# A change to a kernel

A Trainium2 kernel in Tile. Each change is traced through the code before it is run; then its result is given, and at the end why.

## The inputs

From the reference program:

~~~python
D_MODEL = 1024
BATCH = 1
SEQ = 256
DEPTH = 2
GRID_W = 64
CTX_LEN = 256
EPS = 1e-6
F32 = jnp.float32
MLA_HEADS = 8
MLA_NOPE = 64
MLA_ROPE = 32
MLA_V = 64
MLA_Q_LORA = 256
MLA_KV_LORA = 128
ROPE_NF = MLA_ROPE // 4
ROPE_BASE = 10000.0
Q_BLOCK = 128
HY_CH = 512
HY_ORDER = 2
HY_BANDS = 16
HY_EMB_DIM = 1 + 2 * HY_BANDS
HY_FILTER_WIDTH = 64
HY_SIN_FREQ = 1.0
HY_DECAY_TARGET = 1e-2
HY_FAST_DECAY = 0.3
HY_SLOW_DECAY = 1.5
HY_MIN_DECAY = math.log(HY_DECAY_TARGET) / HY_SLOW_DECAY
HY_MAX_DECAY = math.log(HY_DECAY_TARGET) / HY_FAST_DECAY
AB_IN = MLA_Q_LORA + MLA_KV_LORA + MLA_ROPE + (HY_ORDER + 1) * HY_CH
AB_OUT = MLA_HEADS * MLA_V + HY_CH
HG_EXPAND = 128
HG_HEADS = D_MODEL // HG_EXPAND
HG_WIDTH = HG_HEADS * HG_EXPAND
HG_CHUNK = 64
FFN_HIDDEN = 2816
N_EVEN = (DEPTH + 1) // 2
N_ODD = DEPTH // 2
kernel_name = 'hybrid_mla_hyena_hgrn2_prefix_dit'
~~~

The reference program's inputs, by name, type and shape:

~~~text
x: float32 [1, 256, 1024]
c: float32 [1, 1024]
ctx: float32 [1, 256, 1024]
c_ctx: float32 [1024]
mod_w: float32 [2, 1024, 6144]
mod_b: float32 [2, 6144]
norm1_g: float32 [2, 1024]
norm2_g: float32 [2, 1024]
ffn_w_up: float32 [2, 1024, 5632]
ffn_conv_w: float32 [2, 3, 5632]
ffn_conv_b: float32 [2, 5632]
ffn_w_down: float32 [2, 2816, 1024]
ab_w_in: float32 [1, 1024, 1952]
mla_q_norm_g: float32 [1, 256]
mla_w_q_b: float32 [1, 256, 768]
mla_kv_norm_g: float32 [1, 128]
mla_w_kv_b: float32 [1, 128, 1024]
hy_conv_w: float32 [1, 3, 1536]
hy_conv_b: float32 [1, 1536]
hy_w1: float32 [1, 33, 64]
hy_b1: float32 [1, 64]
hy_w2: float32 [1, 64, 64]
hy_b2: float32 [1, 64]
hy_w3: float32 [1, 64, 2048]
hy_bias: float32 [1, 2, 512]
ab_w_out: float32 [1, 1024, 1024]
hg_w_in: float32 [1, 1024, 5120]
hg_lb_logits: float32 [2, 2, 1024]
hg_norm_g: float32 [1, 128]
hg_w_out: float32 [1, 1024, 1024]
final_norm_g: float32 [1024]
~~~

## The kernel

This version passes the check below. Parts that the changes do not touch are left out, as marked.

~~~python
import math
from contextlib import ExitStack, contextmanager
import numpy as np
import concourse.bass as bass
import concourse.tile as tile
from concourse import mybir
F32 = mybir.dt.float32
F32R = mybir.dt.float32r
U8 = mybir.dt.uint8
AF = mybir.ActivationFunctionType
ALU = mybir.AluOpType
AX = mybir.AxisListType
PSUM = bass.MemoryType.PSUM
D = 1024
# ... lines 15 to 18 left out
def constants():
# ... lines 20 to 22 left out
    selb = np.zeros((128, 2, 128), np.float32)
    for j in range(4):
        for s in range(2):
            sel[32 * j + s, s] = 1.0
            selb[32 * j + s, s, :] = 1.0
    c["sel"] = sel
    c["selb"] = selb.reshape(128, 256)
    f = np.arange(128) + 0.5
    tp = np.arange(128)
    mats = []
    for par in range(2):
        ang = 2.0 * np.pi * np.outer(2 * tp + par, f) / 512.0
        mats += [np.cos(ang), np.sin(ang)]
    for par in range(2):
        ang = 2.0 * np.pi * np.outer(f, 2 * tp + par) / 512.0
# ... lines 38 to 44 left out
    c["zfeat"] = np.ascontiguousarray(z[order].T)
# ... lines 46 to 62 left out
    c["rope"] = np.concatenate([rc, rs], axis=1)
# ... lines 64 to 71 left out
class Kern:
    def __init__(self, ctx, tc, A, out):
        self.tc, self.nc, self.A, self.out = tc, tc.nc, A, out
        self.ctx = ctx
        P = lambda name, bufs, **k: ctx.enter_context(tc.tile_pool(name=name, bufs=bufs, **k))
        self.const = P("const", 1)
        self.wp = P("wp", 1)
        self.RB, self.HB = 2, 4
    def pool(self, name, side="left"):
        return self.tc.tile_pool(name=name, bufs=1, side=side, reuse_waits="tile")
    def banks(self, name, **n):
        self.nbank = n
        assert sum(n.values()) <= 8
        @contextmanager
        def cm():
            with self.tc.tile_pool(name="ps_" + name, bufs=1, space=PSUM, reuse_waits="tile") as p:
                self.ps = p
                self.nbank = n
                yield p
        return cm()
    def bank(self, tag):
        return self.ps.tile([128, 512], F32, tag=tag, bufs=self.nbank[tag], name=tag)
    def mmps(self):
        return self.bank("mm")
    def tpps(self):
        return self.bank("tp")
# ... lines 98 to 104 left out
    def split_w(self, v):
# ... lines 106 to 112 left out
        nc.vector.tensor_tensor(lv, v, hv.bitcast(F32), op=ALU.subtract)
        return hv, lv
    def mm3(self, ps, l, r, start, stop):
        mm = self.nc.tensor.matmul
        mm(ps, lhsT=l[0], rhs=r[0], start=start, stop=False)
        mm(ps, lhsT=l[0], rhs=r[1], start=False, stop=False)
        mm(ps, lhsT=l[1], rhs=r[0], start=False, stop=stop)
    def rstd(self, pool, ss, n, d, tag):
        nc = self.nc
        r = pool.tile([128, n], F32, tag=tag, bufs=2, name=tag)
        nc.gpsimd.tensor_scalar(r, ss, 1.0 / d, EPS, op0=ALU.mult, op1=ALU.add)
        nc.gpsimd.tensor_tensor(r, r, self.mhalf[:, :n], op=ALU.pow)
        return r
    def gemm_b(self, actf, kbs, tiles, W, wkb0, c0, n, evac, chunk=4):
# ... lines 127 to 141 left out
        for t in tiles:
            evac(t, acc[t])
    def setup(self):
        nc, A, const = self.nc, self.A, self.const
        ld = nc.scalar.dma_start
        self.dq = nc.sync
        ident = const.tile([128, 128], F32, name="ident")
# ... lines 149 to 158 left out
        src = {
# ... lines 160 to 169 left out
        for l in range(2):
            src[f"fcw{l}"] = A["ffn_conv_w"][l, 0:2, :].rearrange("a b -> (a b)")
            src[f"fcw{l}b"] = A["ffn_conv_w"][l, 2, :]
            src[f"fcb{l}"] = A["ffn_conv_b"][l, :]
        self.cols = {}
        col = const.tile([128, 16 + 124 + 4 * 88], F32, name="col")
        self.colt = col
        self._groups = (g, src)
        self._coff = 0
        self.mhalf = const.tile([128, 16], F32, name="mhalf")
        nc.vector.memset(self.mhalf, -0.5)
        self.cs = const.tile([128, 8, 32], F32, name="cs")
        nc.vector.memset(self.cs, 0.0)
        self.sel = const.tile([128, 2], F32, name="sel")
        ld(out=self.sel, in_=A["sel"])
        self.bt = [const.tile([128, 512], F32, name=f"bt{i}") for i in range(2)]
# ... lines 186 to 188 left out
        self.ah = const.tile([128, 8, 512], F32R, name="ah")
        self.al = const.tile([128, 8, 512], F32R, name="al")
        self.modc = const.tile([128, 2, 4, 8, 2], F32, name="modc")
        self.scal = const.tile([128, 2, 2, 8, 2], F32, name="scal")
    def load_cols(self, gi):
        nc = self.nc
        g, src = self._groups
        n = sum(k for _, k in g[gi])
        rows = self.rowp.tile([128, 128], F32, tag="rows", bufs=2, name="rows")
        o = 0
        for name, k in g[gi]:
            self.dq.dma_start(out=rows[o : o + k, :], in_=src[name].rearrange("(r n) -> r n", n=128))
            self.cols[name] = self._coff + o
            o += k
        tp = self.tpps()
        nc.tensor.transpose(tp[:, :n], rows[:n, :], self.ident[:n, :n])
        nc.vector.tensor_copy(self.colt[:, self._coff : self._coff + n], tp[:, :n])
        self._coff += n
    def cv(self, name, i, n=1):
        o = self.cols[name] + i
        return self.colt[:, o : o + n]
    def mod_chunk(self, layer, part, half, G=None, seqs=(0, 1)):
        nc, A = self.nc, self.A
        c0 = part * D + half * 512
        bt = self.bt[self.bti]
        self.bti ^= 1
# ... lines 215 to 221 stand in the diff
            raw = self.modp.tile([128, 2, 512], F32, tag="mraw", bufs=self.MB, name="mraw")
            nc.sync.dma_start(out=raw, in_=W[h * 256 : h * 256 + 256, c0 : c0 + 512].rearrange("(k p) n -> p k n", p=128))
            raws.append(raw)
        for kb in range(8):
            j = kb % 4
            nc.tensor.matmul(ps[32 * j : 32 * j + 32, :], lhsT=self.cs[:, kb, :], rhs=raws[kb // 2][:, kb % 2, :],
                             start=(kb < 4), stop=(kb >= 4), tile_position=(0, 32 * j))
        row = self.modp.tile([128, 512], F32, tag="modrow", bufs=1, name="modrow")
# ... lines 230 to 241 stand in the diff
            dst = self.modc[:, layer, pi, half * 4 : half * 4 + 4, :]
            nc.vector.tensor_copy(dst, pc[:, :8].rearrange("p (a b) -> p a b", b=2))
            if pi in (1, 3):
                gname = "norm1_g" if pi == 1 else "norm2_g"
                gc = self.cv(gname, layer * 8 + half * 4, 4).unsqueeze(2).broadcast_to((128, 4, 2))
                nc.vector.scalar_tensor_tensor(self.scal[:, layer, pi // 2, half * 4 : half * 4 + 4, :], dst, 1.0, gc,
                                               op0=ALU.add, op1=ALU.mult)
    def square(self, pool, ss, t, c):
        sq = pool.tile([128, 512], F32, tag="sq", bufs=2, name="sq")
        self.nc.scalar.activation(sq, self.x[:, t, c * 512 : c * 512 + 512], AF.Square, accum_out=ss[:, c : c + 1])
    def normed(self, pool, ss, t, inplace=False):
        nc = self.nc
        s1 = pool.tile([128, 1], F32, tag="s1", bufs=4, name="s1")
        nc.gpsimd.tensor_tensor(s1, ss[:, 0:1], ss[:, 1:2], op=ALU.add)
        r = self.rstd(pool, s1, 1, D, "rs")
        xn = self.x[:, t, :] if inplace else pool.tile([128, D], F32, tag="xn", bufs=self.XN, name="xn")
        nc.vector.tensor_scalar(xn, self.x[:, t, :], r, None, op0=ALU.mult)
        return xn
    def new_ss(self):
        ss = self.const.tile([128, 2], F32, tag="ss", bufs=8, name="ss")
        return ss
    def modulate(self, pool, xns, s, layer, which, kps=range(4)):
        nc = self.nc
        for kp in kps:
            tp = self.tpps()
            for b in range(2):
                for i in range(2):
                    k = 2 * kp + b
                    nc.tensor.transpose(tp[:, b * 256 + i * 128 : b * 256 + i * 128 + 128],
                                        xns[i][:, k * 128 : k * 128 + 128], self.ident)
            h = pool.tile([128, 2, 256], F32, tag="hm", bufs=2, name="hm")
            for b in range(2):
                k = 2 * kp + b
                nc.scalar.activation(h[:, b, :], tp[:, b * 256 : b * 256 + 256], AF.Identity,
# ... lines 276 to 280 left out
            nc.vector.tensor_tensor(lo, h, hi.bitcast(F32), op=ALU.subtract)
# ... lines 282 to 285 left out
    def resid(self, pool, G, sss=None):
        nc = self.nc
        def mk(c):
            def evac(t, ps):
                tmp = pool.tile([128, 512], F32, tag="rtmp", bufs=2, name="rtmp")
                nc.vector.tensor_tensor(tmp, ps, G[:, t // 2, c * 512 : c * 512 + 512], op=ALU.mult)
                xs = self.x[:, t, c * 512 : c * 512 + 512]
                nc.vector.tensor_tensor(xs, xs, tmp, op=ALU.add)
                if sss is not None:
                    self.square(pool, sss[t], t, c)
            return evac
# ... lines 297 to 299 left out
    def conv3(self, y, ps, nseq, w, b):
        nc = self.nc
        nc.scalar.activation(y, ps, AF.Identity, scale=w[1], bias=b)
        yv = y.rearrange("p (s t) -> p s t", s=nseq)
        pv = ps.rearrange("p (s t) -> p s t", s=nseq)
        nc.vector.scalar_tensor_tensor(yv[:, :, 1:], pv[:, :, : SEQ - 1], w[0], yv[:, :, 1:], op0=ALU.mult, op1=ALU.add)
        nc.vector.scalar_tensor_tensor(yv[:, :, : SEQ - 1], pv[:, :, 1:], w[2], yv[:, :, : SEQ - 1], op0=ALU.mult, op1=ALU.add)
    def ffn(self, pool, layer, nseq, G, fillers, sss):
        nc, A = self.nc, self.A
# ... lines 309 to 316 left out
        for p0, p1 in parts:
            for b0 in range(p0, p1, 2):
# ... lines 319 to 323 left out
                for sp in range(spl):
                    for b in (b0, b0 + 1):
                        o = (b - b0) * 128
                        for kind, r in ((0, rg), (1, rv)):
                            if sp == 0:
# ... lines 329 to 331 left out
                            c = slice(sp * w, sp * w + w)
# ... lines 333 to 335 left out
                        if sp == spl - 1:
# ... lines 337 to 346 left out
                            nc.vector.tensor_tensor(gl[:, b - p0, :], ys[1], gh[:, b - p0, :].bitcast(F32), op=ALU.subtract)
                if fillers:
                    fillers.pop(0)()
            gt = lambda kb, t: (gh[:, kb, t * 128 : t * 128 + 128], gl[:, kb, t * 128 : t * 128 + 128])
            mkres = self.resid(pool, G, sss if p1 == NHB else None)
            for c in range(2):
                self.gemm_b(gt, list(range(p1 - p0)), tiles, Wd, p0, c * 512, 512, mkres(c))
    def sin_reduced(self, pool, out, ps, bias):
        nc = self.nc
        n = ps.shape[1]
        C1, C2, C3 = 6.28125, 0.0019350051879882812, 3.019916e-07
        MAGIC = 12582912.0
        a = pool.tile([64, n], F32, tag="sa", bufs=1, name="sa")
        k = pool.tile([64, n], F32, tag="sk", bufs=1, name="sk")
        nc.vector.tensor_scalar(a, ps, bias, None, op0=ALU.add)
        nc.vector.tensor_scalar(k, a, 1.0 / (2.0 * math.pi), MAGIC, op0=ALU.mult, op1=ALU.add)
        nc.vector.tensor_scalar(k, k, -MAGIC, None, op0=ALU.add)
        for c in (C1, C2, C3):
# ... lines 365 to 371 stand in the diff
        ld(out=z, in_=A["zfeat"])
        w1 = tmp.tile([33, 64], F32, name="hw1")
        ld(out=w1, in_=A["hy_w1"][0])
        w2 = tmp.tile([64, 64], F32, name="hw2")
        ld(out=w2, in_=A["hy_w2"][0])
        b1 = tmp.tile([64, 1], F32, name="hb1")
        ld(out=b1, in_=A["hy_b1"].rearrange("a b -> b a"))
        b2 = tmp.tile([64, 1], F32, name="hb2")
        ld(out=b2, in_=A["hy_b2"].rearrange("a b -> b a"))
        w3 = tmp.tile([64, 2048], F32, name="hw3")
        nc.sync.dma_start(out=w3, in_=A["hy_w3"][0])
        win = tmp.tile([128, 2, 512], F32, name="win")
        nc.sync.dma_start(out=win.rearrange("p a b -> p (a b)"), in_=A["win"])
        self.dft = sp.tile([128, 8, 128], F32, name="dft")
        nc.sync.dma_start(out=self.dft.rearrange("p a b -> p (a b)"), in_=A["dft"])
        a1 = tmp.tile([64, 256], F32, name="a1")
        a2 = tmp.tile([64, 256], F32, name="a2")
        ps = self.tpps()
        nc.tensor.matmul(ps[:64, :256], lhsT=w1, rhs=z, start=True, stop=True)
        self.sin_reduced(tmp, a1, ps[:64, :256], b1)
# ... lines 392 to 398 stand in the diff
                hf = tmp.tile([128, 512], F32, tag="hf", bufs=2, name="hf")
                hb = tmp.tile([128, 512], F32, tag="hb", bufs=1, name="hb")
                for d, h in ((0, hf), (1, hb)):
                    pp = self.mmps()
                    nc.tensor.matmul(pp, lhsT=a2[:, par * 128 : par * 128 + 128],
                                     rhs=w3[:, (2 * o + d) * 512 : (2 * o + d + 1) * 512], start=True, stop=True)
                    nc.vector.tensor_tensor(h, pp, win[:, par, :], op=ALU.mult)
                if par == 0:
                    dd = tmp.tile([1, 512], F32, tag="dd", bufs=1, name="dd")
                    ld(out=dd, in_=A["hy_bias"][0, o : o + 1, :])
                    nc.vector.memset(hb[0:1, :], 0.0)
                    nc.vector.tensor_tensor(hf[0:1, :], hf[0:1, :], dd, op=ALU.add)
                p = tmp.tile([128, 512], F32, tag="hp", bufs=2, name="hp")
                m = tmp.tile([128, 512], F32, tag="hmn", bufs=2, name="hmn")
                nc.vector.tensor_tensor(p, hf, hb, op=ALU.add)
                nc.gpsimd.tensor_tensor(m, hf, hb, op=ALU.subtract)
                pm.append((p, m))
            for ri in range(2):
                E, O = self.mmps(), self.mmps()
                nc.tensor.matmul(E, lhsT=self.dft[:, ri, :], rhs=pm[0][ri], start=True, stop=True)
# ... lines 419 to 426 stand in the diff
        for par in range(2):
            tp = self.tpps()
            for cb in range(4):
                sv = src[:, cb, s * 256 : s * 256 + 256].rearrange("p (t two) -> p two t", two=2)[:, par, :]
                nc.tensor.transpose(tp[:, cb * 128 : cb * 128 + 128], sv, self.ident)
            u = pool.tile([128, 512], F32, tag="ut", bufs=2, name="ut")
            nc.scalar.copy(u, tp)
            ut.append(u)
        AM = []
        for ri in range(2):
            E, O = self.bank("sc"), self.bank("sc")
            nc.tensor.matmul(E, lhsT=self.dft[:, ri, :], rhs=ut[0], start=True, stop=True)
            nc.tensor.matmul(O, lhsT=self.dft[:, 2 + ri, :], rhs=ut[1], start=True, stop=True)
            es = pool.tile([128, 512], F32, tag="ues", bufs=1, name="ues")
            nc.scalar.copy(es, E)
            a = pool.tile([128, 512], F32, tag=f"ua{ri}", bufs=1, name="ua")
            m = pool.tile([128, 512], F32, tag=f"um{ri}", bufs=1, name="um")
# ... lines 444 to 455 stand in the diff
            eng.tensor_tensor(t1, ar, br, op=ALU.mult)
            eng.tensor_tensor(t2, as_, bs, op=ALU.mult)
            eng.tensor_tensor(t1, t1, t2, op=ALU.subtract)
            eng.tensor_tensor(ar, ar, bs, op=ALU.mult)
            eng.tensor_tensor(as_, as_, br, op=ALU.mult)
            eng.tensor_tensor(t2, ar, as_, op=ALU.add)
# ... lines 462 to 469 stand in the diff
        for cp in range(2):
            ps = self.mmps()
            pv = ps.rearrange("p (c r t) -> p c r t", c=2, r=2)
            for c in range(2):
                cb = 2 * cp + c
                for par in range(2):
                    for ri in range(2):
                        nc.tensor.matmul(pv[:, c, par, :], lhsT=te[ri][par][:, cb * 128 : cb * 128 + 128],
                                         rhs=self.dft[:, 4 + 2 * par + ri, :], start=(ri == 0), stop=(ri == 1))
                evac(cb, pv[:, c, :, :])
    def rope(self, pool, v):
        nc = self.nc
        sh = pool.tile([96, 256], F32, tag="rsh", bufs=1, name="rsh")[64:96, :]
        nc.vector.stream_shuffle(sh, v, [i ^ 8 for i in range(32)])
        nc.vector.tensor_tensor(sh, sh, self.rope_t[64:96, 1, :], op=ALU.mult)
        nc.vector.tensor_tensor(v, v, self.rope_t[64:96, 0, :], op=ALU.mult)
        nc.vector.tensor_tensor(v, v, sh, op=ALU.add)
    def tok(self, t):
        return slice(t * 128, t * 128 + 128)
    def mla_first(self, mp, pool, filler):
        nc, A = self.nc, self.A
# ... lines 491 to 493 left out
        def evac(t, ps):
# ... lines 495 to 499 left out
        self.gemm_b(self.act_t, list(range(8)), [0, 1, 2, 3], A["ab_w_in"][0], 0, 0, 416, evac)
# ... lines 501 to 506 left out
        self.zh = mp.tile([128, 3, 512], F32R, name="zh")
        self.zl = mp.tile([128, 3, 512], F32R, name="zl")
        for b in range(3):
            tp = self.tpps()
            for t in range(4):
                nc.tensor.transpose(tp[:, self.tok(t)], zq[t][:, b * 128 : b * 128 + 128], self.ident)
            tmp = pool.tile([128, 512], F32, tag="ztmp", bufs=1, name="ztmp")
            g = self.cv("mla_q_norm_g", b) if b < 2 else self.cv("mla_kv_norm_g", 0)
            nc.scalar.mul(tmp, tp, g)
            nc.vector.tensor_copy(self.zh[:, b, :], tmp)
            nc.vector.tensor_tensor(self.zl[:, b, :], tmp, self.zh[:, b, :].bitcast(F32), op=ALU.subtract)
        tp = self.tpps()
        for t in range(4):
            nc.tensor.transpose(tp[:96, self.tok(t)], zq[t][:, 320:416], self.ident)
        self.kt = [mp.tile([96, 512], F32, name=f"kt{i}") for i in range(3)]
        kr = self.kt[0][64:96, :]
        nc.scalar.copy(kr, tp[64:96, :])
        self.rope(pool, kr[:, 0:256])
# ... lines 525 to 528 left out
        ov = self.const.tile([128, 2, 4, 512], F32, tag="xo", bufs=1, name="ov")
# ... lines 530 to 536 left out
    def head_weights(self, pool, hp):
        nc, A = self.nc, self.A
        raw = pool.tile([128, 640], F32, tag="hraw", bufs=1, name="hraw")
        nc.sync.dma_start(out=raw[:, :384].rearrange("p (k n) -> p k n", k=2),
                          in_=A["mla_w_q_b"][0][:, hp * 192 : hp * 192 + 192].rearrange("(k p) n -> p k n", p=128))
        nc.sync.dma_start(out=raw[:, 384:], in_=A["mla_w_kv_b"][0][:, hp * 256 : hp * 256 + 256])
# ... lines 543 to 545 left out
        nc.vector.tensor_tensor(l, raw, h.bitcast(F32), op=ALU.subtract)
        self.hw = (h, l)
    def mla_head(self, pool, h):
        nc = self.nc
        if h % 2 == 0:
            self.head_weights(pool, h // 2)
        ps = self.mmps()
        qbh, qbl = [w[:, :384].rearrange("p (k n) -> p k n", k=2) for w in self.hw]
        kvh, kvl = [w[:, 384:] for w in self.hw]
        for k in range(2):
            c = slice((h % 2) * 96, (h % 2) * 96 + 96)
            self.mm3(ps[:96, :], (qbh[:, k, c], qbl[:, k, c]), (self.zh[:, k, :], self.zl[:, k, :]), k == 0, k == 1)
        q = pool.tile([96, 512], F32, tag="q", bufs=3, name="q")
        nc.scalar.mul(q, ps[:96, :], 1.0 / math.sqrt(96.0))
        self.rope(pool, q[64:96, 0:256])
        ps = self.mmps()
        c = slice((h % 2) * 128, (h % 2) * 128 + 128)
        self.mm3(ps, (kvh[:, c], kvl[:, c]), (self.zh[:, 2, :], self.zl[:, 2, :]), True, True)
        k = self.kt[h % 3]
        nc.scalar.copy(k[:64, :], ps[:64, :])
        sums = pool.tile([128, 4], F32, tag="sums", bufs=2, name="sums")
        po = None
        pts = []
        for t in range(4):
            c0, n = (0, 512) if t < 2 else (256, 256)
            sc = self.bank("sc")
            nc.tensor.matmul(sc[:, :n], lhsT=q[:, self.tok(t)], rhs=k[:, c0 : c0 + n], start=True, stop=True)
            nm = pool.tile([128, 1], F32, tag="nm", bufs=4, name="nm")
            nc.vector.tensor_reduce(nm, sc[:, :n], axis=AX.X, op=ALU.max, negate=True)
            p = pool.tile([128, 512], F32, tag="p", bufs=3, name="p")
            nc.scalar.activation(p[:, :n], sc[:, :n], AF.Exp, bias=nm, accum_out=sums[:, t : t + 1])
            tp = self.tpps()
            for j in range(n // 128):
                nc.tensor.transpose(tp[:, j * 128 : j * 128 + 128], p[:, j * 128 : j * 128 + 128], self.ident)
            pt = pool.tile([128, 512], F32, tag="pt", bufs=3, name="pt")
            nc.vector.tensor_copy(pt[:, :n], tp[:, :n])
            if po is None:
                po = self.bank("po")
            for j in range(n // 128):
                nc.tensor.matmul(po[:, t * 64 : t * 64 + 64], lhsT=pt[:, j * 128 : j * 128 + 128],
                                 rhs=self.v[:, c0 // 128 + j, h * 64 : h * 64 + 64],
                                 start=(j == 0), stop=(j == n // 128 - 1))
        ri = pool.tile([128, 4], F32, tag="ri", bufs=2, name="ri")
        nc.vector.reciprocal(ri, sums)
        nc.vector.tensor_tensor(self.o[:, :, h * 64 : h * 64 + 64], po[:, :256].rearrange("p (t c) -> p t c", t=4),
                                ri.unsqueeze(2).broadcast_to((128, 4, 64)), op=ALU.mult)
    def mla_out(self):
        nc = self.nc
        for b in range(4):
            tp = self.tpps()
            for t in range(4):
                nc.tensor.transpose(tp[:, self.tok(t)], self.o[:, t, b * 128 : b * 128 + 128], self.ident)
            nc.scalar.copy(self.ah[:, b, :], tp)
            nc.vector.tensor_tensor(self.al[:, b, :], tp, self.ah[:, b, :].bitcast(F32), op=ALU.subtract)
    def hy_proj(self, vx, c):
        nc, A = self.nc, self.A
        raw = self.load_raw(A["ab_w_in"][0], 0, 8, 416 + c * 256, 256)
        for i in range(2):
            b = 2 * c + i
            h, l = self.split_w(raw[:, :, i * 128 : i * 128 + 128])
            ps = self.mmps()
            for k in range(8):
                self.mm3(ps, (h[:, k, :], l[:, k, :]), (self.ah[:, k, :], self.al[:, k, :]), k == 0, k == 7)
            self.conv3(vx[b // 4][:, b % 4, :], ps, 2, [self.cv("hy_conv_w", tap * 12 + b) for tap in range(3)],
                       self.cv("hy_conv_b", b))
    def load_x(self):
        self.x = self.const.tile([128, 4, D], F32, tag="xo", bufs=1, name="x")
        for s, name in ((0, "x"), (1, "ctx")):
            self.nc.sync.dma_start(out=self.x[:, 2 * s : 2 * s + 2, :],
                                   in_=self.A[name][0].rearrange("(t p) d -> p t d", p=128))
    def layer0(self):
# ... lines 617 to 633 stand in the diff
                        for part in (0, 1):
                            self.mod_chunk(0, part, half)
                        if half == 0:
                            self.load_x()
                            sss = [self.new_ss() for _ in range(4)]
                            for t in range(4):
                                for c in range(2):
                                    self.square(np_, sss[t], t, c)
# ... lines 642 to 675 stand in the diff
                        nc.vector.tensor_tensor(x2, pv, x2, op=ALU.mult)
                        if cb % 2 == 1:
                            z = vx[2][:, cb - 1 : cb + 1, s * 256 : s * 256 + 256]
                            hi = self.ah[:, 3 + cb : 5 + cb, s * 256 : s * 256 + 256]
                            lo = self.al[:, 3 + cb : 5 + cb, s * 256 : s * 256 + 256]
# ... lines 681 to 692 stand in the diff
                    self.mod_chunk(0, *f, G=G)
                mk = self.resid(hp, G)
                for c in range(2):
                    self.gemm_half(0, A["ab_w_out"][0], c, mk(c))
                sss = [self.new_ss() for _ in range(4)]
# ... lines 698 to 704 stand in the diff
                self.modp, self.MB = fp, 4
                G = fp.tile([128, 2, D], F32, name="G2")
                fl = [lambda h=h: self.mod_chunk(0, 5, h, G=G) for h in range(2)]
                for part in (0, 1, 3, 4):
                    for h in range(2):
                        fl.append(lambda p=part, h=h: self.mod_chunk(1, p, h))
                self.sss = [self.new_ss() for _ in range(4)]
                self.ffn(fp, 0, 2, G, fl, self.sss)
                assert not fl
    def gemm_half(self, kb0, W, c, evac):
        raw = self.load_raw(W, kb0, 4, c * 512, 512)
        w = [self.split_w(raw[:, s : s + 2, :]) for s in (0, 2)]
        for t in range(4):
            ps = self.mmps()
            for k in range(4):
                h, l = w[k // 2]
                self.mm3(ps, self.act_t(kb0 + k, t), (h[:, k % 2, :], l[:, k % 2, :]), k == 0, k == 3)
            evac(t, ps)
# ... lines 723 to 727 left out
    def lower_bounds(self, pool):
# ... lines 729 to 732 left out
        self.lb = self.const.tile([128, 16], F32, name="lb")
        self.omlb = self.const.tile([128, 16], F32, name="omlb")
        nc.vector.tensor_tensor(m, lg[:, 0, :], lg[:, 1, :], op=ALU.max)
        for d in range(2):
            nc.vector.tensor_tensor(e[:, d, :], lg[:, d, :], m, op=ALU.subtract)
        nc.scalar.activation(e, e, AF.Exp)
        nc.vector.tensor_tensor(m, e[:, 0, :], e[:, 1, :], op=ALU.add)
# ... lines 740 to 742 left out
        nc.vector.tensor_tensor(self.lb, e[:, 0, :], e[:, 1, :], op=ALU.add)
        nc.vector.tensor_tensor(self.lb, self.lb, e[:, 0, :], op=ALU.subtract)
        nc.vector.tensor_scalar(self.omlb, self.lb, -1.0, 1.0, op0=ALU.mult, op1=ALU.add)
    def gla_proj(self, pool, hp):
        nc, A = self.nc, self.A
        W = A["hg_w_in"][0]
        pq = self.mmps()
        raw = self.load_raw(W, 0, 8, hp * 256, 256)
# ... lines 751 to 760 left out
        K = pool.tile([128, 2, 2, 512], F32, tag="gK", bufs=2, name="gK")
        for d in range(2):
            raw = self.load_raw(W, 0, 8, (1 + d) * D + hp * 256, 256)
            for i in range(2):
# ... lines 765 to 768 left out
                hd = 2 * hp + i
                lb, om = self.lb[:, d * 8 + hd : d * 8 + hd + 1], self.omlb[:, d * 8 + hd : d * 8 + hd + 1]
                fv, kv = F[:, d, i, :], K[:, d, i, :]
                nc.scalar.activation(fv, ps, AF.Sigmoid)
                nc.scalar.activation(kv, ps, AF.Sigmoid, scale=-1.0)
                nc.vector.tensor_scalar(fv, fv, om, lb, op0=ALU.mult, op1=ALU.add)
                nc.vector.tensor_scalar(kv, kv, om, None, op0=ALU.mult)
        return q, F, K
    def gla_chain(self, pool, q, F, K):
# ... lines 778 to 782 left out
        nc.gpsimd.tensor_tensor(ks, K[:, 0, :, 0:256], K[:, 1, :, 0:256], op=ALU.add)
        att = pool.tile([128, 4, 128], F32, tag="gatt", bufs=1, name="gatt")
        pd = self.bank("ga")
# ... lines 786 to 790 left out
        Kf, Qf = K[:, 0, 0, 0:1], Q[:, 0, 0, 0:1]
# ... lines 792 to 798 left out
        for lv in range(8):
            b = 1 << lv
            Tf, tstep = Ts[lv]
            if lv < 7:
                pa = self.bank("ga")
# ... lines 804 to 814 left out
            else:
                px = self.bank("ga")
                for i in range(2):
                    nc.tensor.matmul(px[:, self.tok(2 * i)], lhsT=K[:, 0, i, 0:128], rhs=Q[:, 1, i, 128:256], start=True, stop=True)
                    nc.tensor.matmul(px[:, self.tok(2 * i + 1)], lhsT=K[:, 1, i, 128:256], rhs=Q[:, 0, i, 0:128], start=True, stop=True)
                X = pool.tile([128, 4, 128], F32, tag="gX", bufs=1, name="gX")
                nc.scalar.copy(X.rearrange("p a b -> p (a b)"), px)
            if lv < 7:
                kd, ko, to = [[2 * b, 512 // b], [1, b]], 0, 0
                td = [[2, 512 // b], [0, b]]
            else:
                kd, ko, to = [[512, 2], [1, b]], 256, 2
                td = [[4, 2], [0, b]]
            for d in range(2):
                kv = self.fap(Kf, d * 1024 + ko + (0 if d == 0 else b), kd)
                tv = self.fap(Tf, d * tstep + to + (1 if d == 0 else 0), td)
# ... lines 831 to 837 left out
        return att, X, Q, K
    def gla_out(self, pool, hp, att, X, Q, K):
        nc = self.nc
        S = pool.tile([128, 4, 128], F32, tag="gS", bufs=1, name="gS")
        pS = self.bank("ga")
        for i in range(2):
            tp = self.tpps()
            for d in range(2):
                for t in range(2):
                    nc.tensor.transpose(tp[:, self.tok(2 * d + t)], K[:, d, i, 256 + t * 128 : 384 + t * 128], self.ident)
            kt = pool.tile([128, 4, 128], F32, tag="gkt", bufs=2, name="gkt")
            nc.scalar.copy(kt.rearrange("p a b -> p (a b)"), tp)
            hd = 2 * hp + i
# ... lines 851 to 855 left out
        po = self.bank("ga")
        for i in range(2):
            hd = 2 * hp + i
            vc = slice(hd * 128, hd * 128 + 128)
            for t in range(2):
                j = 2 * i + t
                o = po[:, self.tok(j)]
                mm = nc.tensor.matmul
                mm(o, lhsT=att[:, j, :], rhs=self.vi[:, t, vc], start=True, stop=False)
                mm(o, lhsT=X[:, 2 * i + 1 - t, :], rhs=self.vi[:, 1 - t, vc], start=False, stop=False)
                mm(o, lhsT=Q[:, 1, i, self.tok(t)], rhs=S[:, 2 * i, :], start=False, stop=False)
                mm(o, lhsT=Q[:, 0, i, self.tok(t)], rhs=S[:, 2 * i + 1, :], start=False, stop=True)
# ... lines 868 to 870 left out
        nc.scalar.copy(os_.rearrange("p a b -> p (a b)"), po)
        nc.gpsimd.tensor_tensor(sq, os_, os_, op=ALU.mult)
        nc.vector.tensor_reduce(ss, sq, axis=AX.X, op=ALU.add)
        r = self.rstd(pool, ss, 4, 128, "gr")
        nc.vector.tensor_tensor(os_, os_, r.unsqueeze(2).broadcast_to((128, 4, 128)), op=ALU.mult)
        tp = self.tpps()
        for j in range(4):
            nc.tensor.transpose(tp[:, self.tok(j)], os_[:, j, :], self.ident)
        nc.scalar.mul(self.oT[:, 2 * hp : 2 * hp + 2, :], tp.rearrange("p (a b) -> p a b", a=2), self.cv("hg_norm_g", 0))
    def layer1(self):
        nc, A = self.nc, self.A
        W = A["hg_w_in"][0]
        with self.banks("hg", mm=4, ga=2, tp=2):
            with self.pool("n3") as np_:
                self.norm_mod(np_, self.sss, (0, 1), 1, 0)
            with self.pool("hg") as hg:
# ... lines 887 to 891 left out
                self.vi = hg.tile([128, 4, D], F32, name="vi")
                self.oT = hg.tile([128, 8, 256], F32, name="oT")
                def values(c):
                    def evac(t, ps):
                        nc.scalar.copy(self.vi[:, t, c * 512 : c * 512 + 512], ps)
                    self.gemm_b(self.act_t, list(range(8)), [0, 1, 2, 3], W, 0, 3 * D + c * 512, 512, evac)
                def gate(c):
                    raw = self.load_raw(W, 0, 8, 4 * D + c * 256, 256)
# ... lines 900 to 909 left out
                def gated(c, sg):
                    sv = sg.rearrange("p (a b) -> p a b", a=2)
                    nc.vector.tensor_tensor(sv, sv, self.oT[:, 2 * c : 2 * c + 2, :], op=ALU.mult)
                    hi, lo = self.ah[:, 2 * c : 2 * c + 2, 256:512], self.al[:, 2 * c : 2 * c + 2, 256:512]
                    nc.scalar.copy(hi, sv)
                    nc.vector.tensor_tensor(lo, sv, hi.bitcast(F32), op=ALU.subtract)
                with self.pool("gla") as gp:
                    pr = self.gla_proj(gp, 0)
                    for hp in range(4):
                        ch = self.gla_chain(gp, *pr)
                        if hp == 0:
                            for c in range(2):
                                values(c)
                        if hp < 3:
                            pr = self.gla_proj(gp, hp + 1)
                        else:
                            sgs = [gate(c) for c in range(4)]
# ... lines 927 to 933 stand in the diff
                for h in range(2):
                    self.mod_chunk(1, 2, h, G=G, seqs=(0,))
                sss = [self.new_ss() for _ in range(2)]
                mk = self.resid(hg, G, sss)
                for c in range(2):
                    self.gemm_b(lambda kb, t: self.act_t(kb, t + 2), list(range(8)), [0, 1], A["hg_w_out"][0], 0, c * 512, 512, mk(c))
                self.norm_mod(hg, sss, (0,), 1, 1)
            with self.pool("ffn1") as fp:
                self.modp, self.MB = fp, 4
                G = fp.tile([128, 1, D], F32, name="G4")
                fg = fp.tile([128, D], F32, name="fg")
                nc.scalar.dma_start(out=fg, in_=A["final_norm_g"].partition_broadcast(128))
                fl = [lambda h=h: self.mod_chunk(1, 5, h, G=G, seqs=(0,)) for h in range(2)]
                sss = [self.new_ss() for _ in range(2)]
                self.ffn(fp, 1, 1, G, fl, sss)
                for t in range(2):
                    s1 = fp.tile([128, 1], F32, tag="s1", bufs=2, name="s1")
                    nc.gpsimd.tensor_tensor(s1, sss[t][:, 0:1], sss[t][:, 1:2], op=ALU.add)
                    r = self.rstd(fp, s1, 1, D, "rs")
                    for c in range(2):
                        xs = self.x[:, t, c * 512 : c * 512 + 512]
                        nc.vector.scalar_tensor_tensor(xs, xs, r, fg[:, c * 512 : c * 512 + 512], op0=ALU.mult, op1=ALU.mult)
# ... lines 956 to 961 stand in the diff
def build(tc, A, out):
    with ExitStack() as ctx:
        Kern(ctx, tc, A, out).run()
_INS = ["x", "c", "ctx", "c_ctx", "mod_w", "mod_b", "norm1_g", "norm2_g", "ffn_w_up", "ffn_conv_w", "ffn_conv_b",
        "ffn_w_down", "ab_w_in", "mla_q_norm_g", "mla_w_q_b", "mla_kv_norm_g", "mla_w_kv_b", "hy_conv_w", "hy_conv_b",
        "hy_w1", "hy_b1", "hy_w2", "hy_b2", "hy_w3", "hy_bias", "ab_w_out", "hg_w_in", "hg_lb_logits", "hg_norm_g",
        "hg_w_out", "final_norm_g"]
def kernel(**inputs):
    import concourse.bacc as _bacc
    from concourse.bass_utils import run_bass_kernel_spmd as _run
    nc = _bacc.Bacc("TRN2", target_bir_lowering=False, num_devices=1)
    arrays, A = {}, {}
    src = {n: np.ascontiguousarray(inputs[n]) for n in _INS}
    src.update(constants())
    for name, a in src.items():
        arrays[f"in_{name}_dram"] = a
        A[name] = nc.dram_tensor(f"in_{name}_dram", a.shape, mybir.dt.from_np(a.dtype), kind="ExternalInput").ap()
    out = nc.dram_tensor("out_0_dram", (SEQ, D), F32, kind="ExternalOutput").ap()
# ... lines 980 to 982 left out
    return r.results[0]["out_0_dram"].reshape(1, SEQ, D)
~~~

## The check

Each version is built for the chip and then run in the instruction-level simulator with its race detector on. The run must end, and the outputs must be finite and agree with the reference within bounds. A version can fail by a data race, a semaphore race, a deadlock, NaN or inf, wrong values, a read of memory that it has not written, or a refusal by the build. The simulator fills memory that was never written with NaN and refuses most reads of bytes that still belong to an earlier tile. Tile gives a tile its slot at its first write; tiles of one tag take their slots in the order in which the code first writes them, while other ready work may be reordered; a deadlock over slots is found when the kernel is built.

## Change 1, to the kernel above

~~~diff
--- before.py
+++ after.py
@@ -215,7 +215,7 @@
         bsrc = A["mod_b"][layer : layer + 1, c0 : c0 + 512]
         nc.scalar.dma_start(out=bt[0:1, :], in_=bsrc)
         nc.scalar.dma_start(out=bt[1:2, :], in_=bsrc)
-        ps = self.bank("md")
+        ps = self.bank("sc")
         W = A["mod_w"][layer]
         raws = []
         for h in range(4):
@@ -230,12 +230,12 @@
         nc.vector.tensor_tensor(row, ps, bt, op=ALU.add)
         if part in (2, 5):
             for s in seqs:
-                pg = self.bank("md")
+                pg = self.bank("sc")
                 nc.tensor.matmul(pg, lhsT=self.selb[:, s, :], rhs=row, start=True, stop=True)
                 nc.scalar.copy(G[:, s, half * 512 : half * 512 + 512], pg)
         else:
             pi = {0: 0, 1: 1, 3: 2, 4: 3}[part]
-            pc = self.bank("md")
+            pc = self.bank("sc")
             for b in range(4):
                 nc.tensor.matmul(pc[:, 2 * b : 2 * b + 2], lhsT=row[:, b * 128 : b * 128 + 128], rhs=self.sel,
                                  start=True, stop=True)
@@ -365,7 +365,7 @@
             nc.vector.scalar_tensor_tensor(a, k, -c, a, op0=ALU.mult, op1=ALU.add)
         nc.vector.tensor_scalar(a, a, 3.1415925, -3.1415925, op0=ALU.min, op1=ALU.max)
         nc.scalar.activation(out, a, AF.Sin)
-    def hyena_spec(self, sp, tmp):
+    def hyena_spec(self, sp, kps, tmp):
         nc, A = self.nc, self.A
         ld = self.dq.dma_start
         z = tmp.tile([33, 256], F32, name="zf")
@@ -392,7 +392,7 @@
         ps = self.tpps()
         nc.tensor.matmul(ps[:64, :256], lhsT=w2, rhs=a1, start=True, stop=True)
         self.sin_reduced(tmp, a2, ps[:64, :256], b2)
-        self.K = sp.tile([128, 2, 4, 512], F32, name="kspec")
+        self.K = [kps[o].tile([128, 4, 512], F32, name=f"kspec{o}") for o in range(2)]
         for o in range(2):
             pm = []
             for par in range(2):
@@ -419,8 +419,8 @@
                 nc.tensor.matmul(O, lhsT=self.dft[:, 2 + ri, :], rhs=pm[1][ri], start=True, stop=True)
                 es = tmp.tile([128, 512], F32, tag="es", bufs=1, name="es")
                 nc.scalar.copy(es, E)
-                nc.vector.tensor_tensor(self.K[:, o, ri, :], es, O, op=ALU.add)
-                nc.vector.tensor_tensor(self.K[:, o, 2 + ri, :], es, O, op=ALU.subtract)
+                nc.vector.tensor_tensor(self.K[o][:, ri, :], es, O, op=ALU.add)
+                nc.vector.tensor_tensor(self.K[o][:, 2 + ri, :], es, O, op=ALU.subtract)
     def long_conv(self, pool, src, s, o, evac):
         nc = self.nc
         ut = []
@@ -444,12 +444,11 @@
             nc.vector.tensor_tensor(a, es, O, op=ALU.add)
             nc.vector.tensor_tensor(m, es, O, op=ALU.subtract)
             AM.append((a, m))
-        T = {}
         K = self.K
         SD = []
         for x in range(2):
             ar, as_ = AM[0][x], AM[1][x]
-            br, bs = K[:, o, 2 * x, :], K[:, o, 2 * x + 1, :]
+            br, bs = K[o][:, 2 * x, :], K[o][:, 2 * x + 1, :]
             eng = nc.vector if x == 0 else nc.gpsimd
             t1 = pool.tile([128, 512], F32, tag=f"t1{x}", bufs=1, name="t1")
             t2 = pool.tile([128, 512], F32, tag=f"t2{x}", bufs=1, name="t2")
@@ -462,8 +461,7 @@
             SD.append((t1, t2))
         te = []
         for ri in range(2):
-            e = pool.tile([128, 512], F32, tag=f"te{ri}", bufs=1, name="te")
-            od = pool.tile([128, 512], F32, tag=f"to{ri}", bufs=1, name="to")
+            e, od = AM[ri]
             nc.vector.tensor_tensor(e, SD[0][ri], SD[1][ri], op=ALU.add)
             nc.vector.tensor_tensor(od, SD[0][ri], SD[1][ri], op=ALU.subtract)
             te.append((e, od))
@@ -617,17 +615,17 @@
         nc, A, tc = self.nc, self.A, self.tc
         with ExitStack() as lc:
             sp = lc.enter_context(self.pool("hysp"))
-            with self.banks("start", mm=4, tp=2, md=2):
-                sctx = ExitStack()
-                s2 = sctx.enter_context(self.pool("spec"))
-                with self.pool("n1") as np_, self.pool("start") as st:
+            with self.banks("start", mm=4, tp=2, sc=2):
+                rctx = ExitStack()
+                k0 = rctx.enter_context(self.pool("k0", "right"))
+                with self.pool("spec", "right") as s2, self.pool("n1", "right") as np_, self.pool("start", "right") as st:
                     self.modp, self.MB = st, 8
                     self.rowp = s2
                     self.load_cols(0)
                     nc.scalar.activation(self.cs[:, :, 0], self.cv("c", 0, 8), AF.Silu)
                     nc.scalar.activation(self.cs[:, :, 1], self.cv("c_ctx", 0, 8), AF.Silu)
                     self.dq = nc.scalar
-                    self.hyena_spec(sp, s2)
+                    self.hyena_spec(sp, (k0, sp), s2)
                     self.dq = nc.gpsimd
                     self.load_cols(1)
                     for half in range(2):
@@ -642,34 +640,46 @@
                             xns = [self.normed(np_, sss[t], t, True) for t in range(4)]
                         for s in range(2):
                             self.modulate(np_, xns[2 * s : 2 * s + 2], s, 0, 0, kps=(2 * half, 2 * half + 1))
-                sctx.close()
                 vxp = lc.enter_context(self.pool("vx"))
-                vx = [vxp.tile([128, 4, 512], F32, name=f"vx{i}") for i in range(3)]
+                vx = [None] + [vxp.tile([128, 4, 512], F32, name=f"vx{i}") for i in (1, 2)]
                 mctx = ExitStack()
-                mp = mctx.enter_context(self.pool("mla", "right"))
-                with self.pool("mla1", "right") as m1:
-                    self.rope_t = sp.tile([96, 2, 256], F32, name="rope_t")
-                    self.dq.dma_start(out=self.rope_t[64:96].rearrange("p a b -> p (a b)"), in_=A["rope"])
-                    self.rowp = m1
-                    self.mla_first(mp, m1, lambda: self.hy_proj(vx, 0))
-                    self.selb = self.const.tile([128, 2, 128], F32, name="selb")
-                    self.dq.dma_start(out=self.selb.rearrange("p a b -> p (a b)"), in_=A["selb"])
-                    for gi in range(2, 6):
-                        self.load_cols(gi)
-            with self.banks("attn", mm=3, sc=2, tp=2, po=1):
-                with self.pool("mla2") as m2:
-                    for h in range(8):
-                        if 1 <= h < 6:
-                            self.hy_proj(vx, h)
-                        self.mla_head(m2, h)
-                self.mla_out()
-                mctx.close()
-            with self.banks("conv", mm=2, sc=3, tp=2, md=1), self.pool("hyc") as hp:
+                mp = mctx.enter_context(self.pool("mla"))
+                hp = rctx.enter_context(self.pool("hyc1", "right"))
+                m1 = rctx.enter_context(self.pool("mla1", "right"))
+                vx[0] = hp.tile([128, 4, 512], F32, name="vx0")
+                self.rope_t = sp.tile([96, 2, 256], F32, name="rope_t")
+                self.dq.dma_start(out=self.rope_t[64:96].rearrange("p a b -> p (a b)"), in_=A["rope"])
+                self.rowp = m1
                 def ev1(s):
                     def f(cb, pv):
                         x1 = vx[1][:, cb, s * 256 : s * 256 + 256].rearrange("p (t two) -> p two t", two=2)
                         nc.vector.tensor_tensor(x1, pv, x1, op=ALU.mult)
                     return f
+                self.mla_first(mp, m1, lambda: [self.hy_proj(vx, c) for c in (0, 1)])
+                self.selb = self.const.tile([128, 2, 128], F32, name="selb")
+                self.dq.dma_start(out=self.selb.rearrange("p a b -> p (a b)"), in_=A["selb"])
+                for gi in range(2, 6):
+                    self.load_cols(gi)
+                self.hy_proj(vx, 2)
+                self.long_conv(hp, vx[0], 0, 0, ev1(0))
+                self.hy_proj(vx, 3)
+                self.long_conv(hp, vx[0], 1, 0, ev1(1))
+                rctx.close()
+            g1p = lc.enter_context(self.pool("g1", "right"))
+            G = g1p.tile([128, 2, D], F32, name="G1")
+            self.modp, self.MB = g1p, 2
+            with self.banks("attn", mm=3, sc=2, tp=2, po=1):
+                fill = [(2, 0), (2, 1), (3, 0), (3, 1), (4, 0), (4, 1)]
+                with self.pool("mla2") as m2:
+                    for h in range(8):
+                        if h in self.HYH:
+                            self.hy_proj(vx, self.HYH[h])
+                        self.mla_head(m2, h)
+                        if h in self.MODH:
+                            self.mod_chunk(0, *fill.pop(0), G=G)
+                self.mla_out()
+                mctx.close()
+            with self.banks("conv", mm=3, sc=3, tp=2), self.pool("hyc") as hp:
                 def ev2(s):
                     def f(cb, pv):
                         x2 = vx[2][:, cb, s * 256 : s * 256 + 256].rearrange("p (t two) -> p two t", two=2)
@@ -681,12 +691,7 @@
                             nc.scalar.copy(hi, z)
                             nc.gpsimd.tensor_tensor(lo, z, hi.bitcast(F32), op=ALU.subtract)
                     return f
-                self.modp, self.MB = hp, 2
                 self.load_x()
-                G = hp.tile([128, 2, D], F32, name="G1")
-                fill = [(2, 0), (2, 1), (3, 0), (3, 1), (4, 0), (4, 1)]
-                for s in range(2):
-                    self.long_conv(hp, vx[0], s, 0, ev1(s))
                 for s in range(2):
                     self.long_conv(hp, vx[1], s, 1, ev2(s))
                 for f in fill:
@@ -698,7 +703,7 @@
                 mk = self.resid(hp, G, sss)
                 for c in range(2):
                     self.gemm_half(4, A["ab_w_out"][0], c, mk(c))
-        with self.banks("ffn0", mm=5, tp=2, md=1):
+        with self.banks("ffn0", mm=5, tp=2, sc=1):
             with self.pool("n2") as np_:
                 self.norm_mod(np_, sss, (0, 1), 0, 1)
             with self.pool("ffn0") as fp:
@@ -927,7 +932,7 @@
                         self.gla_out(gp, hp, *ch)
                 for c in range(4):
                     gated(c, sgs[c])
-        with self.banks("hgo", mm=5, tp=2, md=1):
+        with self.banks("hgo", mm=5, tp=2, sc=1):
             with self.pool("hgo") as hg:
                 self.modp, self.MB = hg, 4
                 G = hg.tile([128, 1, D], F32, name="G3")
@@ -956,6 +961,7 @@
                         nc.sync.dma_start(out=self.out[t * 128 : t * 128 + 128, c * 512 : c * 512 + 512], in_=xs)
     def run(self):
         self.XN = 4
+        self.HYH, self.MODH = {1: 4, 4: 5}, (0, 2, 3, 5, 6, 7)
         self.setup()
         self.layer0()
         self.layer1()
~~~

### Trace

1. Hunks in order.
- `mod_chunk`: the three PSUM tiles move from tag "md" to "sc".
- `hyena_spec`: takes `kps`; `K` splits into `kspec0` (pool `k0`, right) and `kspec1` (`sp`), each [128,4,512].
- K writes and `long_conv` reads are re-indexed as `K[o][:, ...]`; the unused `T` goes.
- `long_conv`: `e, od` reuse `AM[ri]` in place of tags te/to.
- `layer0`: start banks become mm=4, tp=2, sc=2; pools move to the right side; `vx[0]` moves to `hyc1`; the o=0 convolutions move into the start scope; G1 and `modp` move to `g1`; `mod_chunk` calls enter the head loop; conv banks become mm=3, sc=3, tp=2.
- ffn0 and hgo banks: md=1 becomes sc=1.
- `run`: `HYH={1:4, 4:5}`, `MODH=(0,2,3,5,6,7)`.

2. Bank counts. start 4+2+2=8, attn 3+2+2+1=8, conv 3+3+2=8, ffn0 and hgo 5+2+1=8. Every scope that calls `mod_chunk` or `long_conv` has "sc". The "hg" scope lacks it, and no printed line there asks for it.

3. Can "sc" deadlock? With sc=1, `ps` is read once by `row = ps + bt`, and `pg`/`pc` matmuls read `row` in SBUF, so the slot is free first. With sc=2 in start, `long_conv` takes E and O together. For ri=0, `es` copies E, and `a`, `m` read O. For ri=1, E needs the first slot, freed by the copy, and O needs the second, freed by `m`. Nothing in that chain waits on ri=1. In attn, each head's `sc` tiles are released by the max and the Exp; `mod_chunk` takes `ps`, released by the add, then for part 2 `pg` for s=0 and s=1 and for parts 3 and 4 `pc`, each released by its copy. No cycle forms.

4. K indices. Writes fill `K[o][:, ri]` and `K[o][:, 2+ri]`, covering 0..3. Reads use `2x` and `2x+1`, also 0..3. `K[0]` is read only before `rctx.close()`; `K[1]` lives in `sp` until `lc` ends.

5. Reuse of `AM`. The x loop consumes `AM[0][x]`, `AM[1][x]` into `t1`, `t2`, which are separate tiles. `e, od = AM[ri]` are written after both x trips and read only `SD`. Tile orders these VectorE writes after GpSimd's x=1 accesses to `um0` and `um1`. The next call takes `ua`/`um` slots after the inverse matmuls release them. Those matmuls use "mm" banks, which earlier code frees. The values are unchanged.

6. Projection order. `hy_proj(c)` writes blocks b=2c, 2c+1 into `vx[b//4][:, b%4]`.
- c=0,1 fill `vx[0]` inside `mla_first`, assuming the filler is called as in the base (line left out).
- c=2 fills `vx[1]` blocks 0,1; c=3 fills blocks 2,3.
- c=4 (h=1) and c=5 (h=4) fill `vx[2]`.

7. Is `vx[1]` complete before `ev1(0)`? The new order is `hy_proj(vx, 2)`, `long_conv(hp, vx[0], 0, 0, ev1(0))`, `hy_proj(vx, 3)`, `long_conv(..., 1, 0, ev1(1))`. `long_conv` runs `for cp in range(2)`, `for c in range(2)`, `cb = 2*cp + c`, and calls `evac(cb, ...)` for cb=0..3. `ev1(0)` executes `tensor_tensor(x1, pv, x1)` with `x1 = vx[1][:, cb, 0:256]`.
- cb=0,1: written by `hy_proj(2)` (b=4,5). These reads are sound.
- cb=2,3: the writer is b=6,7, from `hy_proj(3)`, which is traced after this call.

The tile got its slot at the b=4 write. Columns 1024..1279 and 1536..1791 of each partition have no writer under the name `vx1` when the read is traced. Tile takes dependencies from trace order, so `conv3` of `hy_proj(3)` is ordered after this read and write, not before. The early read happens on every schedule.

8. What do those bytes hold? `vx` is a left pool opened after `hysp`. In the base, `spec`, `n1` and `start` were left pools, closed before `vx` opened. Now they sit on the right. The only earlier scoped left pool printed is `hysp`, which is still open. The left bytes under `vx1` therefore likely had no earlier tile and carry the NaN fill. The left region could reach bytes the right pools used, so the extent matters.

9. Extent of the closed right pools, per partition.
- `k0`: 8 KiB, still open.
- `start`: `mraw` 8×4=32 KiB plus `modrow` 2 KiB.
- `spec`: `w3` 8, `win` 4, `hf` 4, `hb` 2, `hp` 4, `hmn` 4, `es` 2, `dd` 2, `sa`/`sk` 2, `a1`/`a2` 2, `zf` 1, `rows` 1, small weights about 1, near 37 KiB.
- `n1`: `sq` 4 and `hm` 4, about 8 KiB.
- Right total: about 87 KiB, so it reaches down to about 121 KiB of 208.

On the left: `ah`+`al` 32, `xo` 16, `bt` 4, small constants about 5, so about 57 KiB. `hysp` adds `dft` 4, `kspec1` 8 and `rope_t` 2, giving 71 KiB. The size of `wp` is in left-out lines. `vx1` block 2 lies 4 KiB into `vx`, so overlap needs `wp` of about 46 KiB or more. `load_raw` moves [128,8,256] fp32, 8 KiB each, with `RB=2`, and the split halves have `HB=4`. That is 16 KiB plus either 16 or 32 KiB. The layout is borderline and cannot be settled from the printed lines.

10. Consequence in each case. If the bytes belonged to a closed tile, the simulator refuses the read. If they were never written, the read is still of unwritten memory. `conv3`, traced later, begins with `activation(y, ps, Identity...)` over the whole 512-column block, overwriting the product. If the read went unflagged, blocks 2,3 of sequence 0 would lack the convolution factor, and the final output would be finite but wrong. Either way the first event is the unwritten read.

11. Remaining places.
- `MODH` has six entries and pops all six `fill` items, so the later `for f in fill` is empty. `selb` is loaded before the first part 2 call.
- Parts 3 and 4 write `modc` slots 2,3 and `scal` slot 1; `modc` slot 2 and `scal` slot 1 are read by the later `norm_mod`.
- `hy_proj(4)` and `hy_proj(5)` read `ah`/`al` before `mla_out` overwrites them.
- Left pools nest as `mla`, `mla2`, then `hyc`. On the right, `rctx` closes before `g1` opens.
- `hy_conv_w` is needed at the filler, as in the base.
- Peak SBUF with `mla`, `hyc1` and `mla1` all open cannot be summed. `hyc1` holds about 30 KiB: `vx0` 8, `ut` 4, `ues` 2, `ua`/`um` 8, `t1`/`t2` 8. A refusal for space is possible but not shown.

12. Weighing. The read of `vx[1][:, 2:4, 0:256]` in `ev1(0)` before `hy_proj(vx, 3)` is certain on every schedule. A space refusal would come earlier but is only possible. Wrong values would follow only if the read went unflagged. The forecast is a failure at the read of bytes that `vx1` has not written.

Verdict before the run: it reads memory that it has not written, or goes out of bounds (chance of passing: 3 in 100).

### Result

The version read memory that it had not written, or went out of bounds.

~~~text
RuntimeError: Attempt to read data for sbuf tensor vx1_492 (id: 106) accessed memory that's potentially conflicting with
  - mraw_394 (line 222, 
~~~

## Trying a fix

Step 7 found this fault: `ev1(0)` reads `vx1` blocks 2 and 3 before `hy_proj(vx, 3)` writes them. The message names `vx1_492`, and `mraw_394` of line 222 is the earlier tile on those bytes. Both projections must precede the first convolution; the message is cut.

~~~diff
--- before.py
+++ after.py
@@ -662,6 +662,6 @@
                     self.load_cols(gi)
                 self.hy_proj(vx, 2)
+                self.hy_proj(vx, 3)
                 self.long_conv(hp, vx[0], 0, 0, ev1(0))
-                self.hy_proj(vx, 3)
                 self.long_conv(hp, vx[0], 1, 0, ev1(1))
                 rctx.close()
~~~

`hy_proj(vx, 2)` and `hy_proj(vx, 3)` now write all four blocks of `vx[1]` before either `ev1` multiplies them, and no later projection overwrites the products. No tile, bank or pool is added, and the build had already reached the simulator. The projections release their banks and raw slots without waiting on a convolution. The remaining risk is a second fault in the attention or conv scope that the early stop hid. Chance of passing: 91 in 100.

The patched version passed the check.

The pass confirms the cause, and the patch cures the fault; the patched version was not run on a chip. The try's "Both projections must precede the first convolution" is too strong: only the callback `ev1(0)` at `cb` 2 and 3 needs `hy_proj(vx, 3)` first, while the transforms before it read `vx[0]`. The patch gives up the change's placement of the first convolution between the two projections, and keeps the rest.

## Why change 1 failed

The rule comes from the checker: most reads of bytes that still belong to an earlier tile are refused, this one among them. Tile orders a read only behind writers traced before it, and the slot that `vx1` took at its first write does not make its other blocks written. Before the change, all six `hy_proj` calls were traced before the "conv" scope. A chip would be harmed too (not run): by the code, `conv3`'s `activation(y, ps, AF.Identity, ...)` overwrites the product.

The trace in hindsight. The forecast was right. Step 7 decided it. Step 8's guess that the bytes "likely had no earlier tile and carry the NaN fill" is false: the message names an earlier owner. Step 9's sums hold on a recount, but the size of `wp` rests on left-out lines; the result settles that the regions overlapped. Steps 2, 6 and 11 leaned on left-out lines as well (no request for "sc" inside the "hg" scope, the filler call, peak SBUF). The space doubt is settled: the failing version was built and reached the simulator, and the patched version passed. No run showed a second fault.

To carry over. When a call whose callback reads or updates a tile is moved ahead of a writer of that tile, list every block index the callback reads and check that each block's writer is traced before it; the tile's first write covers only the blocks it names.
